# A change to a kernel

A Trainium2 kernel in Tile for eight cores. Each change is traced through the code before it is run; then its result is given, and at the end why.

## The inputs

From the reference program:

~~~python
D_MODEL = 1024
BATCH = 1
SEQ = 1024
DEPTH = 2
N_META = 16
N_MIXERS = 2
N_ATTN_LAYERS = (DEPTH + N_MIXERS - 1) // N_MIXERS
N_REC_LAYERS = DEPTH // N_MIXERS
HEAD_DIM = 128
N_Q_HEADS = D_MODEL // HEAD_DIM
N_KV_HEADS = 2
GROUP = N_Q_HEADS // N_KV_HEADS
ATTN_IN = (N_Q_HEADS + 2 * N_KV_HEADS) * HEAD_DIM
WINDOW = 128
ATTN_BLOCK = 128
ROPE_THETA = 10000.0
REC_HEAD_DIM = 128
N_REC_HEADS = D_MODEL // REC_HEAD_DIM
REC_IN = 5 * D_MODEL
REC_CHUNK = 64
D_FF = 4 * D_MODEL
EPS = 1e-6
kernel_name = "hybrid_swa_hgrn2_meta_encoder"
_drawn_inputs = setup_float32
def setup_float32(seed: int = 0) -> dict:
    key = jax.random.key(0)
    ks = jax.random.split(key, 16)
    nrm = lambda k, shape, scale: jax.random.normal(k, shape, jnp.float32) * scale
    return {
        "x": nrm(ks[0], (BATCH, SEQ, D_MODEL), 1.0),
        "meta_tokens": nrm(ks[1], (N_META, D_MODEL), 1.0),
        "mix_norm_w": 1.0 + nrm(ks[2], (DEPTH, D_MODEL), 0.02),
        "mlp_norm_w": 1.0 + nrm(ks[3], (DEPTH, D_MODEL), 0.02),
        "attn_w_in": nrm(ks[4], (N_ATTN_LAYERS, D_MODEL, ATTN_IN), D_MODEL ** -0.5),
        "attn_w_out": nrm(ks[5], (N_ATTN_LAYERS, N_Q_HEADS * HEAD_DIM, D_MODEL), (N_Q_HEADS * HEAD_DIM) ** -0.5),
        "attn_q_norm_w": 1.0 + nrm(ks[6], (N_ATTN_LAYERS, HEAD_DIM), 0.02),
        "attn_k_norm_w": 1.0 + nrm(ks[7], (N_ATTN_LAYERS, HEAD_DIM), 0.02),
        "attn_sink": nrm(ks[8], (N_ATTN_LAYERS, N_Q_HEADS), 0.5),
        "rec_w_in": nrm(ks[9], (N_REC_LAYERS, D_MODEL, REC_IN), D_MODEL ** -0.5),
        "rec_w_out": nrm(ks[10], (N_REC_LAYERS, D_MODEL, D_MODEL), D_MODEL ** -0.5),
        "rec_lb_fwd": nrm(ks[11], (DEPTH, D_MODEL), 0.5),
        "rec_lb_bwd": nrm(ks[12], (DEPTH, D_MODEL), 0.5),
        "rec_out_norm_w": 1.0 + nrm(ks[13], (N_REC_LAYERS, REC_HEAD_DIM), 0.02),
        "mlp_w_up": nrm(ks[14], (DEPTH, D_MODEL, D_FF), D_MODEL ** -0.5),
        "mlp_w_down": nrm(ks[15], (DEPTH, D_FF, D_MODEL), D_FF ** -0.5),
    }
def setup_float32(seed=0):
    import zlib
    import numpy as np
    out = dict(_drawn_inputs(seed))
    spreads = {}
    factors = {'mix_norm_w': 4.807,
     'attn_q_norm_w': 8.0,
     'attn_k_norm_w': 8.0,
     'attn_sink': 8.0,
     'rec_lb_fwd': 5.987,
     'rec_lb_bwd': 5.963,
     'rec_out_norm_w': 20.901,
     'mlp_norm_w': 7.107}
    for name, (base, spread) in spreads.items():
        noise = np.random.default_rng([zlib.crc32(name.encode()), seed]).standard_normal(out[name].shape)
        drawn = base * np.exp(spread * noise) if base else spread * noise
        out[name] = __import__('jax').numpy.asarray(drawn.astype(out[name].dtype))
    for name, factor in factors.items():
        out[name] = (out[name] * factor).astype(out[name].dtype)
    return out
def setup_inputs():
    return {k: jnp.asarray(v).astype(jnp.bfloat16) for k, v in setup_float32(0).items()}
~~~

## The kernel

This version passes the check below. Parts that the changes do not touch are left out, as marked.

~~~python
import ml_dtypes
import numpy as np
from concourse import bass, mybir
F32, BF, HF = mybir.dt.float32, mybir.dt.bfloat16, mybir.dt.float16
ACT, ALU = mybir.ActivationFunctionType, mybir.AluOpType
AX = mybir.AxisListType
EPS = 1e-6
NEG = -1e30
ALL = [list(range(8))]
def input_shard_spec():
    return {}
def _tables():
    bf = ml_dtypes.bfloat16
    inv = 10000.0 ** (-np.arange(0, 128, 2, dtype=np.float64) / 128)
    ang = np.arange(1040, dtype=np.float64)[:, None] * inv[None, :]
    cos = np.concatenate([np.cos(ang), np.cos(ang)], 1).T
    sin = np.concatenate([np.sin(ang), np.sin(ang)], 1).T
    cs = np.zeros((8, 2, 128, 400), np.float32)
    mask = np.full((8, 128, 400), NEG, np.float32)
    a = np.arange(128)
    for c in range(8):
        blocks = [(c - 1) % 8, (c + 1) % 8, c]
        pos = np.concatenate([16 + 128 * b + a for b in blocks] + [np.arange(16)])
        cs[c, 0], cs[c, 1] = cos[:, pos], sin[:, pos]
        if c > 0:
            mask[c, :, 0:128] = np.where(a[:, None] <= a[None, :], 0.0, NEG)
        if c < 7:
            mask[c, :, 128:256] = np.where(a[None, :] <= a[:, None], 0.0, NEG)
        mask[c, :, 256:400] = 0.0
    mm = np.zeros((64, 144), np.float32)
    m = np.arange(64) % 16
    mm[:, :128] = np.where(a[None, :] <= 112 + m[:, None], 0.0, NEG)
    sel = (np.arange(64)[:, None] // 16 == np.arange(4)[None, :]).astype(np.float32)
    rot = np.zeros((128, 128), np.float32)
    rot[np.arange(64) + 64, np.arange(64)] = -1.0
    rot[np.arange(64), np.arange(64) + 64] = 1.0
    ident = np.eye(128, dtype=np.float32)
    q64 = np.arange(64)
    same = a[:, None] // 32 == q64[None, :] // 16
    rec = np.zeros((8, 137), np.float32)
    for c in range(8):
        m = rec[c, :128].reshape(8, 8, 2)
        for j in range(8):
            for i in range(8):
                m[j, i, 0] = j < i < c
                m[j, i, 1] = c < i < j
        rec[c, 128 + c] = 0.0 if c == 0 else -30000.0
        rec[c, 136] = c == 0
    blk = (a[:, None] // 16) == (a[None, :] // 16)
    mf = (blk & (a[None, :] >= a[:, None])).astype(np.float32)
    mb = (blk & (a[None, :] <= a[:, None])).astype(np.float32)
    return dict(
        cs=cs, mask=mask.astype(bf), mm=mm.astype(bf), sel=sel,
        mats=np.stack([ident, rot, np.ones((128, 128)), mf, mb], 1).astype(bf),
        half=np.stack([ident, rot], 1).astype(np.float16),
        halves=np.concatenate([same & (a[:, None] % 32 < 16), same & (a[:, None] % 32 >= 16)], 1).astype(bf),
        scanm=np.tile(np.concatenate([np.arange(512) % 128 != 0, np.arange(64) % 16 != 0]).astype(np.float32), (128, 1)),
        rec=np.repeat(rec[:, None, :], 128, 1),
    )
def kernel(tc, ins, outs):
    nc = tc.nc
    V, S, G, T = nc.vector, nc.scalar, nc.gpsimd, nc.tensor
    dma = nc.sync.dma_start
    pid = nc.sync.partition_id()
    tabs = {k: nc.inline_tensor(v, name="tab_" + k) for k, v in _tables().items()}
    with (
        tc.tile_pool(name="const", bufs=1) as cp,
        tc.tile_pool(name="wring", bufs=8) as wp,
        tc.tile_pool(name="keep", bufs=1) as kp,
        tc.psum_pool(name="ps", bufs=8) as pp,
    ):
        def psum(shape, dt=F32):
            return pp.tile(shape, dt, tag="b", name="b")
        zeros = cp.tile([128, 512], BF, name="zeros")
        V.memset(zeros[:], 0.0)
        def psum_acc(shape):
            t = psum(shape)
            n = int(np.prod(shape[1:]))
            f = t[:] if len(shape) == 2 else t[:].rearrange("p a b -> p (a b)")
            T.matmul(f, zeros[:, 0:128], zeros[:, 0:n], start=True, stop=False, skip_group_check=True)
            return t
        def wtile(src):
            t = wp.tile([128, src.shape[1], src.shape[2]], BF, tag="w", name="w")
            dma(out=t[:], in_=src)
            return t
        S.preload_act_table_set("natural_log_exp_and_others")
        eps = cp.tile([128, 1], F32, name="eps")
        V.memset(eps[:], EPS)
        lnqs = cp.tile([128, 1], F32, name="lnqs")
        V.memset(lnqs[:], float(-0.5 * np.log(128.0)))
        def rstd_of(out, ss, n, bias=0.0):
            S.activation(out, ss, ACT.Ln, bias=eps[0 : out.shape[0], :], scale=1.0 / n)
            S.activation(out, out, ACT.Exp, scale=-0.5, bias=bias)
        hT = kp.tile([128, 8, 144], F32, name="hT")
        mats = cp.tile([128, 5, 128], BF, name="mats")
        ident, ones = mats[:, 0, :], mats[:, 2, :]
        mask_dir = [mats[:, 3, :], mats[:, 4, :]]
        half = cp.tile([128, 2, 128], HF, name="half")
        hident, rotm = half[:, 0, :], half[:, 1, :]
        vecs = cp.tile([128, 67], F32, name="vecs")
        W_MIX, W_MLP, W_QG, W_KG, W_LBF, W_LBB, W_ON = 0, 16, 32, 33, 34, 50, 66
        with tc.tile_pool(name="attn", bufs=1) as ap:
            x = ins["x"][0]
            xs = []
            for b, blk in enumerate([(pid + 7) % 8, (pid + 1) % 8, pid]):
                t = ap.tile([128, 1024], BF, name="x%d" % b)
                dma(out=t[:], in_=x[bass.ds(blk * 128, 128), :])
                xs.append(t)
            xm = ap.tile([16, 1024], BF, name="xm")
# ... lines 110 to 114 left out
            rows = ap.tile([67, 128], BF, name="rows")
# ... lines 116 to 126 left out
            cs = ap.tile([128, 2, 400], F32, name="cs")
            dma(out=cs[:], in_=tabs["cs"][bass.ds(pid, 1), :, :, :].rearrange("o t p n -> p (o t) n"))
            wq = [wtile(w_in[:, :, 0:512]), wtile(w_in[:, :, 512:1024])]
            mask = ap.tile([128, 400], BF, name="mask")
            dma(out=mask[:], in_=tabs["mask"][bass.ds(pid, 1), :, :].rearrange("o p n -> p (o n)"))
            mmask = ap.tile([64, 144], BF, name="mmask")
            dma(out=mmask[:], in_=tabs["mm"][:, :])
            sel = ap.tile([64, 4], F32, name="sel")
            dma(out=sel[:], in_=tabs["sel"][:, :])
            sinkb = ap.tile([128, 8], BF, name="sinkb")
            dma(out=sinkb[:], in_=ins["attn_sink"][0:1, :].partition_broadcast(128))
            ss = ap.tile([128, 4], F32, name="ss")
            V.memset(ss[:], 1.0)
            for b in (2, 3, 0, 1):
                n = xs[b].shape[0]
                junk = ap.tile([128, 1024], BF, tag="junk", name="junk", bufs=2)
# ... lines 143 to 148 left out
            rstd = ap.tile([128, 4], F32, name="rstd")
            rstd_of(rstd[:], ss[:], 1024)
            xh = []
            for b in range(4):
                n = xs[b].shape[0]
                t = ap.tile([n, 1024], HF, name="xh%d" % b)
# ... lines 155 to 159 left out
            hnT = ap.tile([128, 8, 400], HF, name="hnT")
# ... lines 161 to 170 left out
            kT = ap.tile([128, 2, 400], HF, name="kT")
            qT = ap.tile([128, 8, 144], HF, name="qT")
            def qk_sq(p, nh, n, bias):
                sq = ap.tile([128, 432], BF, tag="qksq", name="qksq", bufs=3)[:, 0 : nh * n]
                S.activation(sq, p, ACT.Square)
                return sq
            def qk_norm(p, sq, gain, nh, n, bias):
                pss = psum([128, nh * n])
                T.matmul(pss[:], ones, sq, start=True, stop=True)
                rs = ap.tile([128, 432], F32, tag="qkr", name="qkr", bufs=2)[:, 0 : nh * n]
                rstd_of(rs, pss[:], 128, bias)
                g = ap.tile([128, 432], HF, tag="qkg", name="qkg", bufs=3)[:, 0 : nh * n]
                V.scalar_tensor_tensor(out=g, in0=p, scalar=gain, in1=rs, op0=ALU.mult, op1=ALU.mult)
                return g
            def qk_rope(g, out, nh, n, ctab, stab):
                pr = psum([128, nh * n])
                T.matmul(pr[:], rotm, g, start=True, stop=True)
                t1 = ap.tile([128, 432], F32, tag="qk1", name="qk1", bufs=2)[:, 0 : nh * n]
                t2 = ap.tile([128, 432], F32, tag="qk2", name="qk2", bufs=2)[:, 0 : nh * n]
                sh = lambda v: v.rearrange("p (h n) -> p h n", h=nh)
                bc = lambda v: v.unsqueeze(1).broadcast_to([128, nh, n])
                G.tensor_tensor(sh(t1), sh(g), bc(ctab), ALU.mult)
                V.tensor_tensor(sh(t2), sh(pr[:]), bc(stab), ALU.mult)
                V.tensor_tensor(out, sh(t1), sh(t2), ALU.add)
            vb = ap.tile([128, 3, 256], BF, name="vb")
            vm = ap.tile([16, 256], BF, name="vm")
            GAIN_K, GAIN_Q = vecs[:, W_KG : W_KG + 1], vecs[:, W_QG : W_QG + 1]
            def k_mm(g):
                p = psum([128, 400])
                for ko in range(8):
                    T.matmul(p[:], wkv[:, ko, 128 * g : 128 * g + 128], hnT[:, ko, :], start=ko == 0, stop=ko == 7)
                return p[:], qk_sq(p[:], 1, 400, 0.0)
            def v_mm(b):
                n = xs[b].shape[0]
                p = psum([128, 256])
                for ko in range(8):
                    T.matmul(p[0:n, :], hnT[:, ko, 128 * b : 128 * b + n], wkv[:, ko, 256:512], start=ko == 0, stop=ko == 7)
                V.tensor_copy(vb[:, b, :] if b < 3 else vm[:], p[0:n, :])
            def q_mm(i):
                p = psum([128, 2, 144])
                for h in (2 * i, 2 * i + 1):
                    for ko in range(8):
                        T.matmul(p[:, h % 2, :], wq[h // 4][:, ko, 128 * (h % 4) : 128 * (h % 4) + 128],
                                 hnT[:, ko, 256:400], start=ko == 0, stop=ko == 7)
                f = p[:].rearrange("p h n -> p (h n)")
                return f, qk_sq(f, 2, 144, lnqs[:])
# ... lines 217 to 240 left out
            def residual(half):
                p = psum([128, 4, 144], BF)
                for i in range(4):
                    ko = 4 * half + i
                    T.transpose(p[:, i, 0:128], xs[2][:, 128 * ko : 128 * ko + 128], ident)
                    T.transpose(p[:, i, 128:144], xm[:, 128 * ko : 128 * ko + 128], ident[0:16, 0:16])
                V.tensor_copy(hT[:, 4 * half : 4 * half + 4, :], p[:])
# ... lines 248 to 250 left out
            qm = ap.tile([128, 8, 16], HF, name="qm")
# ... lines 252 to 254 left out
            sink = ap.tile([128, 8], F32, name="sink")
            nsink = ap.tile([128, 8], F32, name="nsink")
            V.tensor_copy(sink[:], sinkb[:])
            V.tensor_scalar(nsink[:], sinkb[:], -1.0, None, ALU.mult)
            oT = ap.tile([128, 8, 144], BF, name="oT")
            def softmax(p, n, cols, sk, nsk, nh, name):
                nm = ap.tile([128, 4], F32, tag="nm" + name, name="nm", bufs=2)[0:n, 0:nh]
                den = ap.tile([128, 4], F32, tag="den" + name, name="den", bufs=2)[0:n, 0:nh]
                es = ap.tile([128, 4], F32, tag="es" + name, name="es", bufs=2)[0:n, 0:nh]
                pr = ap.tile([128, nh, cols], BF, tag="pr" + name, name="pr", bufs=2)
# ... lines 265 to 275 left out
            def scores(g):
                ph = []
                for i in range(4):
                    p = psum([128, 400])
                    T.matmul(p[:], qT[:, 4 * g + i, 0:128], kT[:, g, :], start=True, stop=False)
                    T.matmul(p[:], ident, mask[:], start=False, stop=True)
                    ph.append(p[:])
                return softmax(ph, 128, 400, sink[:, 4 * g : 4 * g + 4], nsink[:, 4 * g : 4 * g + 4], 4, "r")
            def attend(g, pr):
                pt = ap.tile([128, 3, 4, 128], BF, tag="pt", name="pt", bufs=2)
                ptm = ap.tile([16, 4, 128], BF, tag="ptm", name="ptm", bufs=2)
# ... lines 287 to 300 left out
            msk = ap.tile([64, 2, 4], F32, name="msk")
            ms = ap.tile([64, 2, 2], F32, name="ms")
# ... lines 303 to 306 left out
            def meta_scores(g):
                p = psum([64, 144])
                T.matmul(p[:], qm[:, 4 * g : 4 * g + 4, :].rearrange("p h n -> p (h n)"), kT[:, g, 256:400], start=True, stop=False)
                T.matmul(p[:], ident[0:64, 0:64], mmask[:], start=False, stop=True)
                return softmax([p[:]], 64, 144, ms[:, g, 0:1], ms[:, g, 1:2], 1, "m")
            def meta_attend(g, pr):
                p = psum([128, 2, 64], BF)
                T.transpose(p[:, 0, :], pr[0:64, 0, 0:128], ident[0:64, 0:64])
                T.transpose(p[0:16, 1, :], pr[0:64, 0, 128:144], ident[0:64, 0:64])
                mt = ap.tile([128, 64], BF, tag="mt", name="mt", bufs=2)
                mt2 = ap.tile([16, 64], BF, tag="mt2", name="mt2", bufs=2)
                V.tensor_copy(mt[:], p[:, 0, :])
                V.tensor_copy(mt2[:], p[0:16, 1, :])
                po = psum([128, 4, 16])
                T.matmul(po[:], vb[:, 2, 128 * g : 128 * g + 128], mt[:], start=True, stop=False)
                T.matmul(po[:], vm[:, 128 * g : 128 * g + 128], mt2[:], start=False, stop=True)
                S.copy(oT[:, 4 * g : 4 * g + 4, 128:144], po[:])
# ... lines 324 to 338 left out
        def feature_norm(pool, wcol, n, out):
            sq = pool.tile([128, 8, n], BF, tag="nsq", name="nsq")
            p = psum([128, n])
            for q in range(4):
                S.activation(sq[:, 2 * q : 2 * q + 2, :], hT[:, 2 * q : 2 * q + 2, 0:n], ACT.Square)
                for ko in (2 * q, 2 * q + 1):
                    T.matmul(p[:], ones, sq[:, ko, :], start=ko == 0, stop=ko == 7)
            rs = pool.tile([128, n], F32, tag="nrs", name="nrs")
            rstd_of(rs[:], p[:], 1024)
            for ko in range(8):
                V.scalar_tensor_tensor(out=out[:, ko, :], in0=hT[:, ko, 0:n], scalar=vecs[:, wcol + ko : wcol + ko + 1],
                                       in1=rs[:], op0=ALU.mult, op1=ALU.mult)
        def mlp_up(pool, wu, hn, n, bufs=3):
            z = pool.tile([128, 4, n], BF, tag="z", name="z", bufs=bufs)
            for half in range(2):
                p = psum([128, 2, n])
                for i in range(2):
                    c = 128 * (2 * half + i)
                    for ko in range(8):
                        T.matmul(p[:, i, :], wu[:, ko, c : c + 128], hn[:, ko, :], start=ko == 0, stop=ko == 7)
                r = pool.tile([128, 2, n], BF, tag="r", name="r", bufs=3)
                S.activation(r[:], p[:], ACT.Relu)
                V.tensor_tensor(z[:, 2 * half : 2 * half + 2, :], r[:], r[:], ALU.mult)
            return z
        def mlp_src(layer):
            up = ins["mlp_w_up"][layer].rearrange("(ko p) n -> p ko n", p=128)
            dn = ins["mlp_w_down"][layer].rearrange("(c k p) n -> c p k n", p=128, k=4)
            return up, dn
        with tc.tile_pool(name="mlp0", bufs=1) as mp:
            hn = mp.tile([128, 8, 144], BF, name="hn")
# ... lines 369 to 371 left out
            def down(c, z):
                wd = wtile(dn[c])
                for f in range(8):
                    for kk in range(4):
                        T.matmul(acc[f // 3][:, f % 3, :], wd[:, kk, 128 * f : 128 * f + 128], z[:, kk, :],
                                 start=False, stop=c == 7 and kk == 3, skip_group_check=True)
# ... lines 378 to 386 left out
        om = kp.tile([128, 8, 128], BF, name="om")
        with tc.tile_pool(name="rec", bufs=1) as rp:
            w_rec = ins["rec_w_in"][0].rearrange("(ko p) n -> p ko n", p=128)
            rec_w = lambda t, hh: wtile(w_rec[:, :, 1024 * t + 512 * hh : 1024 * t + 512 * hh + 512])
            scanm = rp.tile([128, 576], F32, name="scanm")
            dma(out=scanm[:], in_=tabs["scanm"][:, :])
            halves = rp.tile([128, 128], BF, name="halves")
            dma(out=halves[:], in_=tabs["halves"][:, :])
            rtab = rp.tile([128, 137], F32, name="rtab")
            dma(out=rtab[:], in_=tabs["rec"][bass.ds(pid, 1), :, :].rearrange("o p n -> p (o n)"))
            lb = rp.tile([128, 2, 2, 8], F32, name="lb")
# ... lines 398 to 407 left out
            KA_SZ, KB_SZ = 5 * 512 + 64, 3 * 512 + 128
            KA = [rp.tile([128, KA_SZ], BF, name="KA%d" % d) for d in range(2)]
            KB = [rp.tile([128, KB_SZ], BF, name="KB%d" % d) for d in range(2)]
            for d in range(2):
                G.memset(KA[d][:], 0.0)
                G.memset(KB[d][:], 0.0)
            mine = rp.tile([128, 8, 144], BF, name="mine")
            feature_norm(rp, W_MIX + 8, 144, mine)
            send = rp.tile([128, 2080], BF, name="send")
            recv = rp.tile([128, 8, 2080], BF, name="recv")
            logs = rp.tile([128, 2, 8], F32, name="logs")
            flat = lambda v: v.rearrange("p h n -> p (h n)")
            r32 = lambda: rp.tile([128, 4, 128], F32, tag="r32", name="r32", bufs=4)
            r16 = lambda name, bufs: rp.tile([128, 4, 128], BF, tag=name, name=name, bufs=bufs)
            def proj_wide(t, hh, evac):
                w = rec_w(t, hh)
                for half in range(2):
                    p = psum([128, 2, 144])
                    for i in range(2):
                        c = 128 * (2 * half + i)
                        for ko in range(8):
                            T.matmul(p[:, i, :], w[:, ko, c : c + 128], mine[:, ko, :], start=ko == 0, stop=ko == 7)
                    evac(half, p)
            def proj(t, hh):
                w = rec_w(t, hh)
                p = psum([128, 4, 128])
                for i in range(4):
                    for ko in range(8):
                        T.matmul(p[:, i, :], w[:, ko, 128 * i : 128 * i + 128], mine[:, ko, 0:128], start=ko == 0, stop=ko == 7)
                return p
            S.preload_act_table_set("sigmoid_and_others")
            UNITS = ((0, 0), (1, 0), (0, 1), (1, 1))
            sig = {}
            sigm = rp.tile([128, 8, 16], F32, name="sigm")
            for d, hh in UNITS:
                s = rp.tile([128, 4, 128], F32, name="sig%d%d" % (d, hh))
                sig[d, hh] = s
                def gates(half, p):
                    S.activation(s[:, 2 * half : 2 * half + 2, :], p[:, :, 0:128], ACT.Sigmoid)
                    o = 4 * hh + 2 * half
                    S.activation(sigm[:, o : o + 2, :], p[:, :, 128:144], ACT.Sigmoid)
# ... lines 449 to 453 left out
            vtok = rp.tile([128, 8, 128], BF, name="vtok")
            vmt = rp.tile([16, 8, 128], BF, name="vmt")
            for hh in range(2):
                vT = rp.tile([128, 4, 144], BF, tag="vT", name="vT", bufs=1)
# ... lines 458 to 465 left out
            um = rp.tile([128, 8, 128], BF, name="um")
            g_, k_ = {}, {}
            qc = rp.tile([128, 2, 8, 128], BF, name="qc")
            last = lambda v: v[:, :, 127:128].broadcast_to([128, 4, 128])
            def totals(d, hh):
                hs = slice(4 * hh, 4 * hh + 4)
# ... lines 472 to 479 left out
                g = f
                S.activation(g[:], f[:], ACT.Ln)
                cum = r32()
                V.tensor_tensor_scan(flat(cum[:]), scanm[:, 0:512], flat(g[:]), 0.0, ALU.mult, ALU.add)
# ... lines 484 to 496 left out
                g_[d, hh], k_[d, hh] = g, k
# ... lines 498 to 505 left out
                out = send[:, 1024 * d + 512 * hh : 1024 * d + 512 * hh + 512].rearrange("p (h n) -> p h n", h=4)
                if d == 1:
                    S.copy(out, pu[:])
                    return
                m = rp.tile([128, 4, 4, 16], F32, tag="m", name="m", bufs=2)
                gm, cm, tm, km = (m[:, i] for i in range(4))
                S.activation(gm, sigm[:, hs, :], ACT.Ln)
                V.tensor_tensor_scan(flat(cm), scanm[:, 512:576], flat(gm), 0.0, ALU.mult, ALU.add)
                V.tensor_tensor(tm, cm[:, :, 15:16].broadcast_to([128, 4, 16]), cm, ALU.subtract)
                S.activation(tm, tm, ACT.Exp)
                V.tensor_scalar(km, sigm[:, hs, :], -1.0, 1.0, ALU.mult, ALU.add)
                kcm = rp.tile([128, 4, 16], BF, tag="kcm", name="kcm", bufs=2)
                V.tensor_tensor(kcm[:], km, tm, ALU.mult)
                p = psum([16, 4, 128], BF)
                for i in range(4):
                    T.transpose(p[:, i, :], kcm[:, i, :], ident)
                kmt = rp.tile([16, 4, 128], BF, tag="kmt", name="kmt", bufs=2)
                V.tensor_copy(kmt[:], p[:])
                p = psum([128, 4, 128])
                for i in range(4):
                    T.matmul(p[:, i, :], kmt[:, i, :], vmt[:, 4 * hh + i, :], start=True, stop=True)
                S.copy(um[:, hs, :], p[:])
                dm = rp.tile([128, 4], F32, tag="dm", name="dm", bufs=2)
                S.activation(dm[:], logs[:, 0, hs], ACT.Exp)
                V.tensor_scalar(dm[:], dm[:], rtab[:, 136:137], None, ALU.mult)
                for i in range(4):
                    V.scalar_tensor_tensor(out=out[:, i, :], in0=um[:, 4 * hh + i, :], scalar=dm[:, i : i + 1],
                                           in1=pu[:, i, :], op0=ALU.mult, op1=ALU.add)
            for d, hh in UNITS:
                totals(d, hh)
            logf = logs[:].rearrange("p d h -> p (d h)")
            V.tensor_copy(send[:, 2048:2064], logf)
            V.tensor_tensor(send[:, 2064:2080], logf, send[:, 2048:2064], ALU.subtract)
            with tc.collective(replica_groups=ALL, shared_outs=[recv[:]], sems=1) as cc:
                inc = cc.remote_dma_broadcast_einops(recv[:], send[:], remote_sem=cc.sems[0], repeat="R p f -> S p R f")
                cc.wait_inc(cc.sems[0], inc, acquire=[recv[:]])
            zq = [proj(0, hh) for hh in range(2)]
            zg = [proj(4, hh) for hh in range(2)]
            e4_, i4_, sm_, t32_ = {}, {}, {}, {}
            for d, hh in UNITS:
# ... lines 546 to 550 left out
                e4, i4 = r16("e4", 4), r16("i4", 4)
                S.activation(e4[:], g_[d, hh][:], ACT.Exp)
                S.activation(i4[:], g_[d, hh][:], ACT.Exp, scale=-1.0)
                sm = rp.tile([128, 288], F32, tag="sm", name="sm", bufs=4)
                T4, P4, T16 = sm[:, 0:128], sm[:, 128:256], sm[:, 256:288]
                V.tensor_copy(T4, g[:, :, 3 if fw else 0])
# ... lines 557 to 559 left out
                V.tensor_copy(p4s[:, :, order[1]], t4s[:, :, order[0]])
                for n in (2, 3):
                    V.tensor_tensor(p4s[:, :, order[n]], p4s[:, :, order[n - 1]], t4s[:, :, order[n - 1]], ALU.add)
                V.tensor_tensor(T16, p4s[:, :, order[3]], t4s[:, :, order[3]], ALU.add)
                S.activation(sm[:], sm[:], ACT.Exp)
                t32 = rp.tile([128, 4, 4], F32, tag="t32", name="t32", bufs=4)
                t16h = T16.rearrange("p (h b e) -> p h b e", h=4, e=2)
                V.tensor_tensor(t32[:], t16h[:, :, :, 0], t16h[:, :, :, 1], ALU.mult)
                e4_[d, hh], i4_[d, hh], sm_[d, hh], t32_[d, hh] = e4, i4, sm, t32
            S.preload_act_table_set("sigmoid_and_others")
            def silu(p, hh, name, gain=None):
                s = r32()
                S.activation(s[:], p[:], ACT.Sigmoid)
                o = rp.tile([128, 4, 128], BF, name="%s%d" % (name, hh))
                if gain is None:
                    V.tensor_tensor(o[:], s[:], p[:], ALU.mult)
                else:
                    V.scalar_tensor_tensor(out=o[:], in0=s[:], scalar=gain, in1=p[:], op0=ALU.mult, op1=ALU.mult)
                return o
# ... lines 579 to 582 left out
            for d, hh in UNITS:
# ... lines 584 to 586 left out
                T4, P4, T16 = sm[:, 0:128], sm[:, 128:256], sm[:, 256:288]
                def diag_a(base, n):
                    v = KA[d][:, base : base + 516 * n].rearrange("p (n y) -> p n y", y=516)[:, :, 0:512]
                    return v.rearrange("p n (b y) -> p n b y", y=16)[:, :, :, 0:4]
# ... lines 591 to 598 left out
                k16 = KA[d][:, 2048:2560] if fw else KA[d][:, 0:512]
                def diag_b(base, n):
                    v = KB[d][:, base : base + 544 * n].rearrange("p (n y) -> p n y", y=544)[:, :, 0:512]
                    return v.rearrange("p n (h y) -> p n h y", y=128)[:, :, :, 0:32]
# ... lines 603 to 608 left out
                V.tensor_tensor(kd[:, :, :, 16 * far : 16 * far + 16], k16v[:, b0 : b0 + 3, :, far, :],
                                t16v[:, b0 : b0 + 3, :, near].unsqueeze(3).broadcast_to([128, 3, 4, 16]), ALU.mult)
                S.copy(kd[:, :, :, 16 * near : 16 * near + 16], k16v[:, b0 : b0 + 3, :, near, :])
                for m in (1, 2):
# ... lines 613 to 617 left out
                    V.tensor_tensor(diag_b(o, n), diag_b(i, n),
# ... lines 619 to 624 left out
                V.tensor_tensor(qcv, q[hh][:], qcv, ALU.mult)
# ... lines 626 to 630 left out
                V.tensor_tensor(q2v[:, :, second, :], q1v[:, :, second, :],
# ... lines 632 to 648 left out
                pmm[d, hh] = rp.tile([128, 4, 64], BF, name="pmm%d%d" % (d, hh))
                V.tensor_tensor(pmm[d, hh][:], pm[:], halves[:, 64 * d : 64 * d + 64].unsqueeze(1).broadcast_to([128, 4, 64]), ALU.mult)
                bm[d, hh] = rp.tile([128, 4, 96], BF, name="bm%d%d" % (d, hh))
                S.copy(bm[d, hh][:], pb[:])
            lg = rp.tile([128, 8, 16], F32, name="lg")
            V.tensor_tensor(lg[:], recv[:, :, 2048:2064], recv[:, :, 2064:2080], ALU.add)
            dec = rp.tile([128, 8, 8], F32, name="dec")
            for hh in range(2):
                hs = slice(4 * hh, 4 * hh + 4)
                prod = r32()[:].rearrange("p h n -> p (h n)").rearrange("p (j h x) -> p j h x", j=8, h=4)
                V.tensor_tensor(prod, lg[:].rearrange("p i (d h) -> p h (i d)", d=2)[:, hs].unsqueeze(1).broadcast_to([128, 8, 4, 16]),
                                rtab[:, 0:128].rearrange("p (j x) -> p j x", j=8).unsqueeze(2).broadcast_to([128, 8, 4, 16]), ALU.mult)
                V.tensor_reduce(dec[:, :, hs], prod, AX.X, ALU.add)
            V.tensor_tensor(dec[:], dec[:], rtab[:, 128:136].unsqueeze(2).broadcast_to([128, 8, 8]), ALU.add)
            S.activation(dec[:], dec[:], ACT.Exp)
            pv_, pt_ = V.partition_id(), T.partition_id()
            V.tensor_copy(recv[:, bass.ds(pv_, 1), 0:1024], um[:].rearrange("p h n -> p (h n)").unsqueeze(1))
# ... lines 666 to 679 left out
            for j in range(8):
                qs = rp.tile([128, 8, 128], BF, tag="qsj", name="qsj", bufs=2)
                dv = (pv_ * -1 + (j + 7)) // 8
                dt = (pt_ * -1 + (j + 7)) // 8
                for h in range(8):
                    V.tensor_scalar(qs[:, h, :], qc[:, bass.ds(dv, 1), h, :].rearrange("p o n -> p (o n)"),
                                    dec[:, j, h : h + 1], None, ALU.mult)
                    T.matmul(po[h // 4][:, h % 4, :], recv[:, j, bass.ds(dt * 1024 + 128 * h, 128)], qs[:, h, :],
                             start=False, stop=j == 7, skip_group_check=True)
# ... lines 689 to 707 left out
        with tc.tile_pool(name="mlp1", bufs=1) as mp:
            hn = mp.tile([128, 8, 128], BF, name="hn1")
            feature_norm(mp, W_MLP + 8, 128, hn)
            hi = mp.tile([128, 8, 128], BF, name="hi")
            lo = mp.tile([128, 8, 128], BF, name="lo")
# ... lines 713 to 717 left out
            for half in range(2):
# ... lines 719 to 729 left out
                y = mp.tile([128, 512], BF, name="y%d" % half)
                S.copy(y[:, 0:256], acc[:, 0:256])
                V.tensor_copy(y[:, 256:512], acc[:, 256:512])
                yall = mp.tile([128, 8, 512], BF, name="yall%d" % half)
# ... lines 734 to 738 left out
~~~

## The check

Each version is built for the chip and then run in the instruction-level simulator with its race detector on. The run must end, and the outputs must be finite and agree with the reference within bounds. A version can fail by a data race, a semaphore race, a deadlock, NaN or inf, wrong values, a read of memory that it has not written, or a refusal by the build. The simulator fills memory that was never written with NaN and refuses most reads of bytes that still belong to an earlier tile. Tile gives a tile its slot at its first write; tiles of one tag take their slots in the order in which the code first writes them, while other ready work may be reordered; a deadlock over slots is found when the kernel is built. The race detector takes semaphore waits and drains, with what follows from them, as order. Queue order serves between TensorE's matmuls and transposes, except in the row-tile case below; on another engine it does not order a compute instruction's write after an earlier compute instruction's read, whatever the distance. It also counts as data races, when nothing orders them, two engines on one PSUM bank and 32-partition quadrant, reads included; two matmuls from different row tiles of one tiling mode into one bank and quadrant; and two Pool instructions in which different Q7 cores both read or both write the same 16 partitions, the cores being counted from each operand's start partition. A wait on an engine's compute instruction covers its earlier compute instructions. Most reads of SBUF or PSUM bytes last written under another tensor's name are refused, padding included.

## Change 1, to the kernel above

~~~diff
--- before.py
+++ after.py
@@ -37,15 +37,8 @@
     ident = np.eye(128, dtype=np.float32)
     q64 = np.arange(64)
     same = a[:, None] // 32 == q64[None, :] // 16
-    rec = np.zeros((8, 137), np.float32)
-    for c in range(8):
-        m = rec[c, :128].reshape(8, 8, 2)
-        for j in range(8):
-            for i in range(8):
-                m[j, i, 0] = j < i < c
-                m[j, i, 1] = c < i < j
-        rec[c, 128 + c] = 0.0 if c == 0 else -30000.0
-        rec[c, 136] = c == 0
+    first = np.zeros((8, 128, 1), np.float32)
+    first[0] = 1.0
     blk = (a[:, None] // 16) == (a[None, :] // 16)
     mf = (blk & (a[None, :] >= a[:, None])).astype(np.float32)
     mb = (blk & (a[None, :] <= a[:, None])).astype(np.float32)
@@ -54,8 +47,8 @@
         mats=np.stack([ident, rot, np.ones((128, 128)), mf, mb], 1).astype(bf),
         half=np.stack([ident, rot], 1).astype(np.float16),
         halves=np.concatenate([same & (a[:, None] % 32 < 16), same & (a[:, None] % 32 >= 16)], 1).astype(bf),
-        scanm=np.tile(np.concatenate([np.arange(512) % 128 != 0, np.arange(64) % 16 != 0]).astype(np.float32), (128, 1)),
-        rec=np.repeat(rec[:, None, :], 128, 1),
+        scanm=np.tile(np.concatenate([np.arange(512) % 128 != 0, np.arange(128) % 16 != 0]).astype(np.float32), (128, 1)),
+        first=first,
     )
 def kernel(tc, ins, outs):
     nc = tc.nc
@@ -65,7 +58,7 @@
     tabs = {k: nc.inline_tensor(v, name="tab_" + k) for k, v in _tables().items()}
     with (
         tc.tile_pool(name="const", bufs=1) as cp,
-        tc.tile_pool(name="wring", bufs=8) as wp,
+        tc.tile_pool(name="wring", bufs=10) as wp,
         tc.tile_pool(name="keep", bufs=1) as kp,
         tc.psum_pool(name="ps", bufs=8) as pp,
     ):
@@ -92,6 +85,12 @@
             S.activation(out, ss, ACT.Ln, bias=eps[0 : out.shape[0], :], scale=1.0 / n)
             S.activation(out, out, ACT.Exp, scale=-0.5, bias=bias)
         hT = kp.tile([128, 8, 144], F32, name="hT")
+        KA_SZ, KB_SZ = 5 * 512 + 64, 3 * 512 + 128
+        KA = [kp.tile([128, KA_SZ], BF, name="KA%d" % d) for d in range(2)]
+        KB = [kp.tile([128, KB_SZ], BF, name="KB%d" % d) for d in range(2)]
+        for d in range(2):
+            G.memset(KA[d][:], 0.0)
+            G.memset(KB[d][:], 0.0)
         mats = cp.tile([128, 5, 128], BF, name="mats")
         ident, ones = mats[:, 0, :], mats[:, 2, :]
         mask_dir = [mats[:, 3, :], mats[:, 4, :]]
@@ -388,12 +387,12 @@
         with tc.tile_pool(name="rec", bufs=1) as rp:
             w_rec = ins["rec_w_in"][0].rearrange("(ko p) n -> p ko n", p=128)
             rec_w = lambda t, hh: wtile(w_rec[:, :, 1024 * t + 512 * hh : 1024 * t + 512 * hh + 512])
-            scanm = rp.tile([128, 576], F32, name="scanm")
+            scanm = rp.tile([128, 640], F32, name="scanm")
             dma(out=scanm[:], in_=tabs["scanm"][:, :])
             halves = rp.tile([128, 128], BF, name="halves")
             dma(out=halves[:], in_=tabs["halves"][:, :])
-            rtab = rp.tile([128, 137], F32, name="rtab")
-            dma(out=rtab[:], in_=tabs["rec"][bass.ds(pid, 1), :, :].rearrange("o p n -> p (o n)"))
+            isfirst = rp.tile([128, 1], F32, name="isfirst")
+            dma(out=isfirst[:], in_=tabs["first"][bass.ds(pid, 1), :, :].rearrange("o p n -> p (o n)"))
             lb = rp.tile([128, 2, 2, 8], F32, name="lb")
             for d in range(2):
                 o = (W_LBF, W_LBB)[d]
@@ -405,16 +404,12 @@
                 S.activation(a, a, ACT.Exp, scale=-1.0)
                 V.tensor_scalar(b, a, -1.0, 1.0, ALU.mult, ALU.add)
                 V.tensor_scalar(a, a, 1e-8, None, ALU.max)
-            KA_SZ, KB_SZ = 5 * 512 + 64, 3 * 512 + 128
-            KA = [rp.tile([128, KA_SZ], BF, name="KA%d" % d) for d in range(2)]
-            KB = [rp.tile([128, KB_SZ], BF, name="KB%d" % d) for d in range(2)]
-            for d in range(2):
-                G.memset(KA[d][:], 0.0)
-                G.memset(KB[d][:], 0.0)
             mine = rp.tile([128, 8, 144], BF, name="mine")
             feature_norm(rp, W_MIX + 8, 144, mine)
-            send = rp.tile([128, 2080], BF, name="send")
-            recv = rp.tile([128, 8, 2080], BF, name="recv")
+            send = rp.tile([128, 8, 260], BF, name="send")
+            recv = rp.tile([128, 8, 260], BF, name="recv")
+            ssend = rp.tile([128, 8, 2, 128], BF, name="ssend")
+            srecv = rp.tile([128, 8, 2, 128], BF, name="srecv")
             logs = rp.tile([128, 2, 8], F32, name="logs")
             flat = lambda v: v.rearrange("p h n -> p (h n)")
             r32 = lambda: rp.tile([128, 4, 128], F32, tag="r32", name="r32", bufs=4)
@@ -463,12 +458,11 @@
                     T.transpose(pm[:, i, :], vT[:, i, 128:144], ident)
                 V.tensor_copy(vtok[:, 4 * hh : 4 * hh + 4, :], p[:])
                 V.tensor_copy(vmt[:, 4 * hh : 4 * hh + 4, :], pm[:])
-            um = rp.tile([128, 8, 128], BF, name="um")
-            g_, k_ = {}, {}
+            um0 = rp.tile([128, 8, 128], BF, name="um0")
+            g_, k_, cum_, kct_ = {}, {}, {}, {}
             qc = rp.tile([128, 2, 8, 128], BF, name="qc")
             last = lambda v: v[:, :, 127:128].broadcast_to([128, 4, 128])
-            def totals(d, hh):
-                hs = slice(4 * hh, 4 * hh + 4)
+            def gate(d, hh):
                 f = sig[d, hh]
                 for i in range(4):
                     h = 4 * hh + i
@@ -477,10 +471,14 @@
                         V.tensor_scalar(sigm[:, h, :], sigm[:, h, :], lb[:, d, 1, h : h + 1], lb[:, d, 0, h : h + 1], ALU.mult, ALU.add)
                 k = r16("k", 4)
                 G.tensor_scalar(k[:], f[:], -1.0, 1.0, ALU.mult, ALU.add)
-                g = f
-                S.activation(g[:], f[:], ACT.Ln)
-                cum = r32()
-                V.tensor_tensor_scan(flat(cum[:]), scanm[:, 0:512], flat(g[:]), 0.0, ALU.mult, ALU.add)
+                S.activation(f[:], f[:], ACT.Ln)
+                g_[d, hh], k_[d, hh] = f, k
+                cum = rp.tile([128, 4, 128], F32, tag="cum", name="cum", bufs=4)
+                V.tensor_tensor_scan(flat(cum[:]), scanm[:, 0:512], flat(f[:]), 0.0, ALU.mult, ALU.add)
+                cum_[d, hh] = cum
+            def carry_keys(d, hh):
+                hs = slice(4 * hh, 4 * hh + 4)
+                cum, g, k = cum_[d, hh], g_[d, hh], k_[d, hh]
                 V.tensor_copy(logs[:, d, hs], cum[:, :, 127])
                 if d == 0:
                     k_in = r32()
@@ -494,7 +492,6 @@
                 S.activation(ek[:], k_in[:], ACT.Exp)
                 V.tensor_tensor(ek[:], ek[:], k[:], ALU.mult)
                 S.activation(qc[:, d, hs, :], q_in[:], ACT.Exp)
-                g_[d, hh], k_[d, hh] = g, k
                 p = psum([128, 4, 128], BF)
                 for i in range(4):
                     T.transpose(p[:, i, :], ek[:, i, :], ident)
@@ -503,69 +500,77 @@
                 pu = psum([128, 4, 128])
                 for i in range(4):
                     T.matmul(pu[:, i, :], kct[:, i, :], vtok[:, 4 * hh + i, :], start=True, stop=True)
-                out = send[:, 1024 * d + 512 * hh : 1024 * d + 512 * hh + 512].rearrange("p (h n) -> p h n", h=4)
+                out = send[:, hs, 128 * d : 128 * d + 128]
                 if d == 1:
-                    S.copy(out, pu[:])
+                    V.tensor_copy(out, pu[:])
                     return
-                m = rp.tile([128, 4, 4, 16], F32, tag="m", name="m", bufs=2)
-                gm, cm, tm, km = (m[:, i] for i in range(4))
-                S.activation(gm, sigm[:, hs, :], ACT.Ln)
-                V.tensor_tensor_scan(flat(cm), scanm[:, 512:576], flat(gm), 0.0, ALU.mult, ALU.add)
-                V.tensor_tensor(tm, cm[:, :, 15:16].broadcast_to([128, 4, 16]), cm, ALU.subtract)
+                S.activation(dm[:, hs], logs[:, 0, hs], ACT.Exp)
+                for i in range(4):
+                    h = 4 * hh + i
+                    V.scalar_tensor_tensor(out=out[:, i, :], in0=um0[:, h, :], scalar=dm[:, h : h + 1],
+                                           in1=pu[:, i, :], op0=ALU.mult, op1=ALU.add)
+            m = rp.tile([128, 4, 8, 16], F32, name="m")
+            gm, cm, tm, km = (m[:, i] for i in range(4))
+            dm = rp.tile([128, 8], F32, name="dm")
+            def meta_state():
+                S.activation(gm, sigm[:], ACT.Ln)
+                V.tensor_scalar(km, sigm[:], -1.0, 1.0, ALU.mult, ALU.add)
+                V.tensor_tensor_scan(flat(cm), scanm[:, 512:640], flat(gm), 0.0, ALU.mult, ALU.add)
+                V.tensor_tensor(tm, cm[:, :, 15:16].broadcast_to([128, 8, 16]), cm, ALU.subtract)
                 S.activation(tm, tm, ACT.Exp)
-                V.tensor_scalar(km, sigm[:, hs, :], -1.0, 1.0, ALU.mult, ALU.add)
-                kcm = rp.tile([128, 4, 16], BF, tag="kcm", name="kcm", bufs=2)
+                kcm = rp.tile([128, 8, 16], BF, name="kcm")
                 V.tensor_tensor(kcm[:], km, tm, ALU.mult)
-                p = psum([16, 4, 128], BF)
-                for i in range(4):
-                    T.transpose(p[:, i, :], kcm[:, i, :], ident)
-                kmt = rp.tile([16, 4, 128], BF, tag="kmt", name="kmt", bufs=2)
+                p = psum([16, 8, 128], BF)
+                for h in range(8):
+                    T.transpose(p[:, h, :], kcm[:, h, :], ident)
+                kmt = rp.tile([16, 8, 128], BF, name="kmt")
                 V.tensor_copy(kmt[:], p[:])
-                p = psum([128, 4, 128])
-                for i in range(4):
-                    T.matmul(p[:, i, :], kmt[:, i, :], vmt[:, 4 * hh + i, :], start=True, stop=True)
-                S.copy(um[:, hs, :], p[:])
-                dm = rp.tile([128, 4], F32, tag="dm", name="dm", bufs=2)
-                S.activation(dm[:], logs[:, 0, hs], ACT.Exp)
-                V.tensor_scalar(dm[:], dm[:], rtab[:, 136:137], None, ALU.mult)
-                for i in range(4):
-                    V.scalar_tensor_tensor(out=out[:, i, :], in0=um[:, 4 * hh + i, :], scalar=dm[:, i : i + 1],
-                                           in1=pu[:, i, :], op0=ALU.mult, op1=ALU.add)
-            for d, hh in UNITS:
-                totals(d, hh)
-            logf = logs[:].rearrange("p d h -> p (d h)")
-            V.tensor_copy(send[:, 2048:2064], logf)
-            V.tensor_tensor(send[:, 2064:2080], logf, send[:, 2048:2064], ALU.subtract)
-            with tc.collective(replica_groups=ALL, shared_outs=[recv[:]], sems=1) as cc:
-                inc = cc.remote_dma_broadcast_einops(recv[:], send[:], remote_sem=cc.sems[0], repeat="R p f -> S p R f")
-                cc.wait_inc(cc.sems[0], inc, acquire=[recv[:]])
-            zq = [proj(0, hh) for hh in range(2)]
-            zg = [proj(4, hh) for hh in range(2)]
+                for hh in range(2):
+                    p = psum([128, 4, 128])
+                    for i in range(4):
+                        T.matmul(p[:, i, :], kmt[:, 4 * hh + i, :], vmt[:, 4 * hh + i, :], start=True, stop=True)
+                    V.tensor_scalar(um0[:, 4 * hh : 4 * hh + 4, :], p[:], isfirst[:, 0:1], None, ALU.mult)
             e4_, i4_, sm_, t32_ = {}, {}, {}, {}
-            for d, hh in UNITS:
+            def block_sums(d, hh):
                 fw = d == 0
                 g = g_[d, hh][:].rearrange("p h (b r) -> p (h b) r", r=4)
                 for r in (1, 2, 3):
                     a, b = (r, r - 1) if fw else (3 - r, 4 - r)
                     V.tensor_tensor(g[:, :, a], g[:, :, a], g[:, :, b], ALU.add)
-                e4, i4 = r16("e4", 4), r16("i4", 4)
-                S.activation(e4[:], g_[d, hh][:], ACT.Exp)
-                S.activation(i4[:], g_[d, hh][:], ACT.Exp, scale=-1.0)
                 sm = rp.tile([128, 288], F32, tag="sm", name="sm", bufs=4)
                 T4, P4, T16 = sm[:, 0:128], sm[:, 128:256], sm[:, 256:288]
-                V.tensor_copy(T4, g[:, :, 3 if fw else 0])
+                G.tensor_copy(T4, g[:, :, 3 if fw else 0])
                 t4s, p4s = (v.rearrange("p (b s) -> p b s", s=4) for v in (T4, P4))
                 order = (0, 1, 2, 3) if fw else (3, 2, 1, 0)
                 G.memset(p4s[:, :, order[0]], 0.0)
-                V.tensor_copy(p4s[:, :, order[1]], t4s[:, :, order[0]])
+                G.tensor_copy(p4s[:, :, order[1]], t4s[:, :, order[0]])
                 for n in (2, 3):
-                    V.tensor_tensor(p4s[:, :, order[n]], p4s[:, :, order[n - 1]], t4s[:, :, order[n - 1]], ALU.add)
-                V.tensor_tensor(T16, p4s[:, :, order[3]], t4s[:, :, order[3]], ALU.add)
+                    G.tensor_tensor(p4s[:, :, order[n]], p4s[:, :, order[n - 1]], t4s[:, :, order[n - 1]], ALU.add)
+                G.tensor_tensor(T16, p4s[:, :, order[3]], t4s[:, :, order[3]], ALU.add)
+                sm_[d, hh] = sm
+            def block_exps(d, hh):
+                e4, i4 = r16("e4", 4), r16("i4", 4)
+                sm = sm_[d, hh]
+                S.activation(i4[:], g_[d, hh][:], ACT.Exp, scale=-1.0)
                 S.activation(sm[:], sm[:], ACT.Exp)
+                S.activation(e4[:], g_[d, hh][:], ACT.Exp)
                 t32 = rp.tile([128, 4, 4], F32, tag="t32", name="t32", bufs=4)
-                t16h = T16.rearrange("p (h b e) -> p h b e", h=4, e=2)
-                V.tensor_tensor(t32[:], t16h[:, :, :, 0], t16h[:, :, :, 1], ALU.mult)
-                e4_[d, hh], i4_[d, hh], sm_[d, hh], t32_[d, hh] = e4, i4, sm, t32
+                t16h = sm[:, 256:288].rearrange("p (h b e) -> p h b e", h=4, e=2)
+                G.tensor_tensor(t32[:], t16h[:, :, :, 0], t16h[:, :, :, 1], ALU.mult)
+                e4_[d, hh], i4_[d, hh], t32_[d, hh] = e4, i4, t32
+            for u in UNITS:
+                gate(*u)
+            meta_state()
+            for u in UNITS:
+                carry_keys(*u)
+            logv = logs[:].rearrange("p d h -> p h d")
+            V.tensor_copy(send[:, :, 256:258], logv)
+            V.tensor_tensor(send[:, :, 258:260], logv, send[:, :, 256:258], ALU.subtract)
+            zq = [proj(0, hh) for hh in range(2)]
+            zg = [proj(4, hh) for hh in range(2)]
+            for u in UNITS:
+                block_sums(*u)
+                block_exps(*u)
             S.preload_act_table_set("sigmoid_and_others")
             def silu(p, hh, name, gain=None):
                 s = r32()
@@ -580,7 +585,7 @@
             sg = [silu(zg[hh], hh, "sg", vecs[:, W_ON : W_ON + 1]) for hh in range(2)]
             S.preload_act_table_set("natural_log_exp_and_others")
             am, pmm, bm = {}, {}, {}
-            for d, hh in UNITS:
+            def intra(d, hh):
                 fw = d == 0
                 k, e4, i4 = flat(k_[d, hh][:]), flat(e4_[d, hh][:]), flat(i4_[d, hh][:])
                 sm = sm_[d, hh]
@@ -606,29 +611,29 @@
                 near, far = (1, 0) if fw else (0, 1)
                 b0 = 0 if fw else 1
                 kd = diag_b(0 if fw else 32, 3)
-                V.tensor_tensor(kd[:, :, :, 16 * far : 16 * far + 16], k16v[:, b0 : b0 + 3, :, far, :],
+                G.tensor_tensor(kd[:, :, :, 16 * far : 16 * far + 16], k16v[:, b0 : b0 + 3, :, far, :],
                                 t16v[:, b0 : b0 + 3, :, near].unsqueeze(3).broadcast_to([128, 3, 4, 16]), ALU.mult)
-                S.copy(kd[:, :, :, 16 * near : 16 * near + 16], k16v[:, b0 : b0 + 3, :, near, :])
+                G.tensor_copy(kd[:, :, :, 16 * near : 16 * near + 16], k16v[:, b0 : b0 + 3, :, near, :])
                 for m in (1, 2):
                     n = 3 - m
                     if fw:
                         o, i, a = 512 * m, 512 * (m - 1), m
                     else:
                         o, i, a = 32 + 32 * m, 512 + 32 + 32 * m, 1
-                    V.tensor_tensor(diag_b(o, n), diag_b(i, n),
+                    G.tensor_tensor(diag_b(o, n), diag_b(i, n),
                                     t32v[:, a : a + n, :].unsqueeze(3).broadcast_to([128, n, 4, 32]), ALU.mult)
                 by = lambda v, y: v.rearrange("p (b y) -> p b y", y=y)
                 q0 = e4
                 q1, q2 = (flat(r16("qs%d" % i, 2)[:]) for i in (1, 2))
                 V.tensor_tensor(q0, flat(q[hh][:]), e4, ALU.mult)
                 qcv = qc[:, d, 4 * hh : 4 * hh + 4, :]
-                V.tensor_tensor(qcv, q[hh][:], qcv, ALU.mult)
+                G.tensor_tensor(qcv, q[hh][:], qcv, ALU.mult)
                 V.tensor_tensor(by(q1, 4), by(q0, 4), P4.unsqueeze(2).broadcast_to([128, 128, 4]), ALU.mult)
                 q1v, q2v = (v.rearrange("p (b e y) -> p b e y", e=2, y=16) for v in (q1, q2))
                 t16q = T16.rearrange("p (b e) -> p b e", e=2)
                 first, second = (0, 1) if fw else (1, 0)
                 S.copy(q2v[:, :, first, :], q1v[:, :, first, :])
-                V.tensor_tensor(q2v[:, :, second, :], q1v[:, :, second, :],
+                G.tensor_tensor(q2v[:, :, second, :], q1v[:, :, second, :],
                                 t16q[:, :, first].unsqueeze(2).broadcast_to([128, 16, 16]), ALU.mult)
                 pa, pm, pb = psum([128, 4, 128]), psum([128, 4, 64]), psum([128, 4, 96])
                 pos = lambda v: v.rearrange("p (i s r) -> p i s r", s=4, r=4)
@@ -650,19 +655,30 @@
                 V.tensor_tensor(pmm[d, hh][:], pm[:], halves[:, 64 * d : 64 * d + 64].unsqueeze(1).broadcast_to([128, 4, 64]), ALU.mult)
                 bm[d, hh] = rp.tile([128, 4, 96], BF, name="bm%d%d" % (d, hh))
                 S.copy(bm[d, hh][:], pb[:])
-            lg = rp.tile([128, 8, 16], F32, name="lg")
-            V.tensor_tensor(lg[:], recv[:, :, 2048:2064], recv[:, :, 2064:2080], ALU.add)
-            dec = rp.tile([128, 8, 8], F32, name="dec")
-            for hh in range(2):
-                hs = slice(4 * hh, 4 * hh + 4)
-                prod = r32()[:].rearrange("p h n -> p (h n)").rearrange("p (j h x) -> p j h x", j=8, h=4)
-                V.tensor_tensor(prod, lg[:].rearrange("p i (d h) -> p h (i d)", d=2)[:, hs].unsqueeze(1).broadcast_to([128, 8, 4, 16]),
-                                rtab[:, 0:128].rearrange("p (j x) -> p j x", j=8).unsqueeze(2).broadcast_to([128, 8, 4, 16]), ALU.mult)
-                V.tensor_reduce(dec[:, :, hs], prod, AX.X, ALU.add)
-            V.tensor_tensor(dec[:], dec[:], rtab[:, 128:136].unsqueeze(2).broadcast_to([128, 8, 8]), ALU.add)
-            S.activation(dec[:], dec[:], ACT.Exp)
-            pv_, pt_ = V.partition_id(), T.partition_id()
-            V.tensor_copy(recv[:, bass.ds(pv_, 1), 0:1024], um[:].rearrange("p h n -> p (h n)").unsqueeze(1))
+            with tc.collective(replica_groups=ALL, shared_outs=[recv[:]], sems=1) as cc:
+                inc = cc.remote_dma_broadcast_einops(recv[:], send[:], remote_sem=cc.sems[0], rearrange="R p S f -> S p R f")
+                for u in UNITS:
+                    intra(*u)
+                cc.wait_inc(cc.sems[0], inc, acquire=[recv[:]])
+            lg = rp.tile([128, 8, 2], F32, name="lg")
+            V.tensor_tensor(lg[:], recv[:, :, 256:258], recv[:, :, 258:260], ALU.add)
+            S.activation(lg[:], lg[:], ACT.Exp)
+            for d in range(2):
+                st_ = [rp.tile([128, 4, 128], F32, tag="cum", name="cum", bufs=4) for _ in range(2)]
+                st = lambda c: st_[c // 4][:, c % 4, :]
+                seq = range(8) if d == 0 else range(7, -1, -1)
+                V.memset(st(seq[0]), 0.0)
+                V.tensor_copy(st(seq[1]), recv[:, seq[0], 128 * d : 128 * d + 128])
+                for a, b in zip(seq[1:], seq[2:]):
+                    V.scalar_tensor_tensor(out=st(b), in0=st(a), scalar=lg[:, a, d : d + 1],
+                                           in1=recv[:, a, 128 * d : 128 * d + 128], op0=ALU.mult, op1=ALU.add)
+                for half in range(2):
+                    S.copy(ssend[:, 4 * half : 4 * half + 4, d, :], st_[half][:])
+            with tc.collective(replica_groups=ALL, shared_outs=[srecv[:]], sems=1) as cc:
+                inc = cc.remote_dma_broadcast_einops(
+                    srecv[:].rearrange("p r d n -> p r (d n)"), ssend[:].rearrange("p s d n -> p s (d n)"),
+                    remote_sem=cc.sems[0], rearrange="R p S f -> S p R f")
+                cc.wait_inc(cc.sems[0], inc, acquire=[srecv[:]])
             po = []
             for hh in range(2):
                 p = psum_acc([128, 4, 128])
@@ -677,15 +693,11 @@
                                  start=False, stop=False, skip_group_check=True)
                         T.matmul(o[:, 32:128] if d == 0 else o[:, 0:96], v, bm[d, hh][:, c, :],
                                  start=False, stop=False, skip_group_check=True)
-            for j in range(8):
-                qs = rp.tile([128, 8, 128], BF, tag="qsj", name="qsj", bufs=2)
-                dv = (pv_ * -1 + (j + 7)) // 8
-                dt = (pt_ * -1 + (j + 7)) // 8
-                for h in range(8):
-                    V.tensor_scalar(qs[:, h, :], qc[:, bass.ds(dv, 1), h, :].rearrange("p o n -> p (o n)"),
-                                    dec[:, j, h : h + 1], None, ALU.mult)
-                    T.matmul(po[h // 4][:, h % 4, :], recv[:, j, bass.ds(dt * 1024 + 128 * h, 128)], qs[:, h, :],
-                             start=False, stop=j == 7, skip_group_check=True)
+            for h in range(8):
+                o = po[h // 4][:, h % 4, :]
+                T.matmul(o, um0[:, h, :], qc[:, 0, h, :], start=False, stop=False, skip_group_check=True)
+                for d in range(2):
+                    T.matmul(o, srecv[:, h, d, :], qc[:, d, h, :], start=False, stop=d == 1, skip_group_check=True)
             for hh in range(2):
                 p = po[hh]
                 sq = r16("osq", 2)
~~~

### Trace

1. Hunks in order.
   - `_tables`: `rec` goes, `first` [8,128,1] comes, and `scanm` grows to 640 columns.
   - `wring` goes from 8 to 10 slots.
   - KA and KB, with their Pool memsets, move from pool `rec` to pool `keep`.
   - `rtab` becomes `isfirst`. `send` and `recv` become [128,8,260]; `ssend` and `srecv` [128,8,2,128] are new.
   - `totals` splits into `gate`, `meta_state` and `carry_keys`. Tag `cum` (4 slots) is new, and `um` becomes `um0`.
   - The per-block sums become `block_sums` and `block_exps`, with several V operations now on G.
   - The first collective now encloses `intra`. A per-head scan and a second collective follow.
   - The closing loop over eight j becomes three matmuls per head.

2. Space. The ring grows by 2 × 8*512*2 = 16384 bytes, and `keep` by 2*(2624+1664)*2 = 17152. Pool `rec` loses those 17152 and 37440 of old send/recv, and gains 16512 for the four new buffers and 8192 of `cum`; `qsj` also goes. The attention phase carries the whole growth. Its printed tiles sum to roughly 75 KB, `const` and `keep` to about 27 KB, and the ring to 81920 bytes. That is near 184 KB, well below about 208 KiB, even with some small tiles unseen.

3. Are KA and KB zero off the diagonals when `intra` reads them? `G.memset(KA[d][:], 0.0)` now runs near the start, into tiles of `keep`, which stay allocated to the end. Only `diag_a`, `diag_b` and the k16 areas are rewritten, for both hh of a direction at the same places. The move changes lifetime, not contents.

4. Tables. `tabs["first"][bass.ds(pid,1)]` has shape [1,128,1], rearranged to [128,1], which matches `isfirst`. `scanm[:, 512:640]` is 0 at every 16th column, so the flat scan over 8 heads of 16 restarts at each head. The tile and its DMA are both 640 wide.

5. `gate`, then `carry_keys`. Four `gate` calls fill four `cum` slots, and `g_` holds the Ln written in place. `carry_keys` needs g before it is summed in fours: all four `carry_keys` calls precede the first `block_sums`, which writes `g[:, :, a]`. Part of `carry_keys` is left out; its printed lines use `cum`, `g`, `k`, and all are bound at its head. `k` is made on G from f before the in-place Ln, so Tile has a write-after-read to order there.

6. `meta_state`. It runs after both d=0 gates, so `sigm[:]` is complete for all 8 heads. `m[:, i]` is [128,8,16]. The transpose target [16,8,128] in BF is 2048 bytes, one bank. The matmuls take K=16 from `kmt[:, 4*hh+i, :]` and `vmt`, four outputs of 128 fp32 per bank, each start and stop, with no partial sum to lose. `um0` is written for both halves before `carry_keys` reads it, and it is zero on cores 1 to 7 through `isfirst`.

7. Is the mask still right with `dm` no longer masked? Old: um*exp(log)*mask + pu. New: `in0=um0` already masked, times exp(log), plus pu. These are equal. `dm[:, hs]` is written by S for that hh just before its use.

8. PSUM slots. `zq` and `zg` hold 4 of 8 banks from their matmuls until `silu`. Between them come only `block_sums` and `block_exps`, which take none. `intra` then takes pa, pm and pb, with the z tiles already consumed. No cycle shows.

9. Operations moved to Pool: does any operand sit in PSUM, which the Trainium skill's PSUM page forbids to GpSimd? T4, P4, T16, t32, kd, k16v, `q[hh]`, qcv, q1v and q2v are all SBUF tiles (`silu` returns an `rp` tile). Patterns have at most three free dims, such as [128,3,4,16]. Mixed fp32 and 16-bit inputs also occur in `G.tensor_tensor(sh(t1), sh(g), bc(ctab), ALU.mult)`. Every operand starts at partition 0, so each Q7 core reads and writes its own 16 partitions. The chain T4 → p4s → T16 therefore never crosses cores, and Tile tracks its dependencies as well.

10. First exchange. `send[:, h, :]` holds U_fwd, U_bwd, two high and two low logs of head h: 128+128+2+2 = 260. All of it is written, by four `carry_keys` and two V lines, before the send. `R p S f -> S p R f` sends slot S to core S, so recv slot R is chunk R of this core's head. `intra` between send and wait touches neither `send` nor `recv`; `wait_inc(..., acquire=[recv[:]])` precedes the first read, by `lg`. As a function, `intra` makes its names local, including m; `q` is read from outside, and `am`, `pmm`, `bm` receive items only. Does the open collective clash with these instructions? Nothing printed in `intra` reads a peer's data.

11. Scan, d=0: st(0)=0, st(1)=U0, st(2)=st(1)*D1+U1, a middle trip st(5)=st(4)*D4+U4, last st(7)=st(6)*D6+U6. Old: the sum over j<c of U_j*exp(sum of logs with j<i<c), the same. For d=1, st(7)=0, st(6)=U7, ..., st(0)=st(1)*D1+U1, matching c<i<j. All eight c are written before `S.copy(ssend...)`. The four `st_` tiles reuse the `cum` slots; the last printed reads of `cum` lie in `carry_keys`, long before. In d=1, `st_[1]` is written first, but both slots are free, so no wait can close a loop.

12. Scalars: `lg[:, a, d : d + 1]` is fp32 [128,1] after Exp of the hi+lo sum. Logs are negative, so Exp cannot overflow.

13. Second exchange. `ssend[:, s]` is the state at chunk s of this core's head; on core S, `srecv[:, R]` is head R's state entering chunk S. Four copies cover all of `ssend`, and the acquire precedes the matmuls. Slots are 256 elements on both sides.

14. Closing matmuls. `srecv[:, h, d, :]` is [k,v], as pu is (kct by vtok), and `qc[:, d, h, :]` is [k,token]; the output is [v,token], as with the old `recv` slice. `um0` adds the meta state for core 0 alone, where st(0)=0. For later cores it arrives through U0, decayed by chunk 0. `psum_acc` sets the bank's bits with its start matmul, and all later ones have start=False. qc is already multiplied by q in `intra`. State rounding to bf16 resembles the old U rounding.

15. Weighing. No certain fault appears in the printed lines. The riskiest access is the scan's read of `recv` after work placed inside the open collective; `cc.wait_inc(cc.sems[0], inc, acquire=[recv[:]])` closes it, and the second acquire does so for `srecv`. What remains is a builder objection to work in the collective, or an effect in the unseen lines. The forecast is a pass.

Verdict before the run: it passes the check (chance of passing: 80 in 100).

### Result

The version passed the check.

## Why change 1 passed

A near version deadlocked:

~~~text
concourse.bass_interp.DeadlockException: Deadlock detected!
Tile r32_1811 (needed by I-1812, InstTensorTensor from kernel.py::485) is waiting for a slot of tag 'r32' (without tag= or offset=, a tile's tag is its name) of pool 'rec' (bufs=4); all of that tag's slots are held by r32_1747, r32_1756, r32_1769, r32_1778.
Tile w_2764 (needed by I-2765, InstDMACopy from kernel.py::77) is waiting for a slot of tag 'w' (without tag= or offset=, a tile's tag is its name) of pool 'wring' (bufs=10); all of that tag's slots are held by w_1904, w_1939, w_1974, w_2009, w_2487, w_2489, w_2592, w_2635, w_2678, w_2721.
[cut]
~~~

From that version to this one:

~~~diff
--- before.py
+++ after.py
@@ -474,5 +474,5 @@
                 S.activation(f[:], f[:], ACT.Ln)
                 g_[d, hh], k_[d, hh] = f, k
-                cum = r32()
+                cum = rp.tile([128, 4, 128], F32, tag="cum", name="cum", bufs=4)
                 V.tensor_tensor_scan(flat(cum[:]), scanm[:, 0:512], flat(f[:]), 0.0, ALU.mult, ALU.add)
                 cum_[d, hh] = cum
@@ -665,12 +665,14 @@
             S.activation(lg[:], lg[:], ACT.Exp)
             for d in range(2):
-                st = rp.tile([128, 8, 128], F32, tag="st", name="st", bufs=2)
+                st_ = [rp.tile([128, 4, 128], F32, tag="cum", name="cum", bufs=4) for _ in range(2)]
+                st = lambda c: st_[c // 4][:, c % 4, :]
                 seq = range(8) if d == 0 else range(7, -1, -1)
-                V.memset(st[:, seq[0], :], 0.0)
-                V.tensor_copy(st[:, seq[1], :], recv[:, seq[0], 128 * d : 128 * d + 128])
+                V.memset(st(seq[0]), 0.0)
+                V.tensor_copy(st(seq[1]), recv[:, seq[0], 128 * d : 128 * d + 128])
                 for a, b in zip(seq[1:], seq[2:]):
-                    V.scalar_tensor_tensor(out=st[:, b, :], in0=st[:, a, :], scalar=lg[:, a, d : d + 1],
+                    V.scalar_tensor_tensor(out=st(b), in0=st(a), scalar=lg[:, a, d : d + 1],
                                            in1=recv[:, a, 128 * d : 128 * d + 128], op0=ALU.mult, op1=ALU.add)
-                S.copy(ssend[:, :, d, :], st[:])
+                for half in range(2):
+                    S.copy(ssend[:, 4 * half : 4 * half + 4, d, :], st_[half][:])
             with tc.collective(replica_groups=ALL, shared_outs=[srecv[:]], sems=1) as cc:
                 inc = cc.remote_dma_broadcast_einops(
~~~

The change was most likely to break over slots. `gate` runs for all four `UNITS` before any `carry_keys`, so four `cum` tiles are live at once. The near version took them with `cum = r32()`, a tag of `bufs=4`. In `carry_keys` the next tile, `k_in = r32()`, then needs a fifth slot while the four holders still await their reads in `logs[:, d, hs], cum[:, :, 127]` and the later lines.

The message fits this: `r32_1811`, needed by a TensorTensor, waits while `r32_1747`, `r32_1756`, `r32_1769` and `r32_1778` hold all four. These are the four `cum` tiles: by the diff's line numbers, line 485 of the message is the one right after `k_in = r32()`, and by then the four calls of `gate` have each taken a slot of `r32` that is not released until `carry_keys` has read it. The wait for `w_2764` on the weight ring is likely a consequence: later projections stall behind `carry_keys`.

The line that keeps it right is `cum = rp.tile([128, 4, 128], F32, tag="cum", name="cum", bufs=4)`: four live tiles, four slots, leaving `r32` to the short temporaries. The scan reuses those slots through `st_`, two tiles per direction, after the last printed reads of `cum`. The rule, tiles of one tag share `bufs` slots and a deadlock over them is found at build, comes from the description of the check and from the message.

On a chip. No chip run of this version is shown, and a pass in the simulator leaves that open.

The trace in hindsight. The forecast was right. Step 5 met the decisive place, "Four `gate` calls fill four `cum` slots", and step 11 the reuse by `st_`; but neither asked whether `k_in = r32()` could still get a slot, which the separate tag settles.

Step 9's "Patterns have at most three free dims, such as [128,3,4,16]" holds: `kd[:, :, :, 16 * far : 16 * far + 16]` has three, and no printed Pool operand has more. 

Steps 2, 5 and 8 leaned on left-out lines. The build settles step 2's space estimate and step 8's bank cycle. Step 10's doubt about work inside the open collective closes more firmly: `wait_inc` executes nothing by default, and later accesses of `recv` wait.

To carry over. When a loop is split so that every unit's tile is made before any is consumed, count the tiles of that tag live together, plus the next one the consumer takes, against `bufs`.
